# A change to a kernel

A Trainium2 kernel in raw Bass. Each change is traced through the code before it is run; then its result is given, and at the end why.

## The inputs

From the reference program:

~~~python
D_MODEL = 1024
BATCH = 1
SEQ = 2048
DEPTH = 1
D_MIX = D_MODEL
HEAD_DIM = 64
W_A = D_MIX // 4
W_B = D_MIX // 4
W_C = D_MIX - W_A - W_B
N_HEADS_A = W_A // HEAD_DIM
N_Q_HEADS = W_C // HEAD_DIM
GQA_GROUP = 4
N_KV_HEADS = N_Q_HEADS // GQA_GROUP
KV_W = N_KV_HEADS * HEAD_DIM
CHUNK = 128
CONV_WIDTH = 31
CONV_PAD = CONV_WIDTH // 2
WINDOW = 128
BLOCK = 128
N_BUCKETS = 32
MAX_DISTANCE = 128
LN_EPS = 1e-5
NEG_INF = -1e30
DEEPNORM_ALPHA = (2 * DEPTH) ** 0.25
DEEPNORM_BETA = (8 * DEPTH) ** -0.25
SPLITS = (W_A, W_A, W_A,
          W_B, W_B, W_B,
          W_C, KV_W, KV_W, W_C)
D_IN = 3 * W_A + 3 * W_B + 2 * W_C + 2 * KV_W
ATTN_WIDTH = 3 * D_MODEL // 4
N_ATTN_HEADS = ATTN_WIDTH // HEAD_DIM
CONV_WIDTH_2 = D_MODEL - ATTN_WIDTH
MIX_WIDTH = ATTN_WIDTH + CONV_WIDTH_2
IN_WIDTH = 4 * ATTN_WIDTH + 4 * CONV_WIDTH_2
CONV_K = 3
DILATED_PATTERNS = ((128, 1), (512, 4), (2048, 16))
ROPE_THETA = 10000.0
NORM_EPS = 1e-6
_drawn_inputs = setup_inputs
def setup_inputs(seed=0):
    out = dict(first_inputs(seed))
    for name, value in second_inputs(seed + 1).items():
        if name != "x":
            out[name + "_2"] = value
    return out
def setup_inputs(seed=0):
    import zlib
    import numpy as np
    out = dict(_drawn_inputs(seed))
    spreads = {}
    factors = {'gmlp_ln_g': 7.308,
     'gmlp_ln_b': 8.0,
     'b_spatial': 3.601,
     'conv_b': 8.0,
     'conv_ln_g': 6.17,
     'conv_ln_b': 8.0,
     'attn_sink': 64.0,
     'rel_bias': 3.238,
     'norm_pre_g_2': 3.735,
     'norm_post_g_2': 46.444}
    for name, (base, spread) in spreads.items():
        noise = np.random.default_rng([zlib.crc32(name.encode()), seed]).standard_normal(out[name].shape)
        drawn = base * np.exp(spread * noise) if base else spread * noise
        out[name] = __import__('jax').numpy.asarray(drawn.astype(out[name].dtype))
    for name, factor in factors.items():
        out[name] = (out[name] * factor).astype(out[name].dtype)
    return out
~~~

## The kernel

This version passes the check below. Parts that the changes do not touch are left out, as marked.

~~~python
import itertools
import concourse.bass as bass
from concourse import mybir
F32 = mybir.dt.float32
FR = mybir.dt.float32r
FH = mybir.dt.float16
BF = mybir.dt.bfloat16
ALU = mybir.AluOpType
ACT = mybir.ActivationFunctionType
S, D = 2048, 1024
NT = S // 128
NEG = -1e30
# ... lines 13 to 23 left out
    def up(self, by=1):
        self.n += by
        return self.h, by
    def at(self, k):
        return self, (self.base + k if k > 0 else 0)
# ... lines 29 to 32 left out
        self.e, self.seen = e, {}
    def wait_ge(self, sem, value):
        if self.seen.get(sem, 0) < value:
            self.seen[sem] = value
            self.e.wait_ge(sem.h, value)
def two_block_program(nc, A, out, ctx, stack):
# ... lines 39 to 43 left out
    def sem(name):
        if name not in named:
            kind = kind_of(name)
            old = spare.get(kind)
            named[name] = old.pop() if old else Sem(ctx.enter_context(nc.semaphore(f"{name}_{next(serial)}")))
            named[name].base = named[name].n
        return named[name]
# ... lines 51 to 69 left out
    def f(ap):
        return ap.bitcast(F32)
    def sb(name, shape, dt=F32, scope=ctx):
        return scope.enter_context(nc.sbuf_tensor(name, shape, dt))
    def sbs(name, n, shape, dt=F32, scope=ctx):
        return [sb(f"{name}{i}", shape, dt, scope) for i in range(n)]
# ... lines 76 to 102 left out
        for dst, src in ((ident[:], A["c_ident"]), (gT[:], A["ln_in_g"].rearrange("(t p) -> p t", p=128)),
                         (bT[:], A["ln_in_b"].rearrange("(t p) -> p t", p=128))):
# ... lines 105 to 113 left out
        for dst, src in pairs:
# ... lines 115 to 117 left out
        ins = None
# ... lines 119 to 169 left out
    def pe_dense(kind, step, g, n, wts, xh, xl, bank):
# ... lines 171 to 180 left out
        for u in range(4):
            ss = slice(512 * g + 128 * u, 512 * g + 128 * u + 128)
            ins = products(bank[:, 128 * u:128 * u + 128], lambda k: (xh[:, k, ss], xl[:, k, ss]),
# ... lines 184 to 190 left out
    def norm_stage(tag, scope, src, gain, shift, gain_ready, x_ready, late, xh, xl, keep, wts, outs, heads, ones):
# ... lines 192 to 201 left out
        if any(splits):
            hbuf, lbuf = sbs(f"{tag}sh", 2, [128, 512], FR, scope), sbs(f"{tag}sl", 2, [128, 512], FR, scope)
# ... lines 204 to 215 left out
        work = [("load", 0)]
# ... lines 217 to 229 left out
        for item in work:
# ... lines 231 to 287 left out
        def pe_program():
            for item in work:
                if item[0] == "turn":
# ... lines 291 to 293 left out
                    for k in range(8):
                        bank, before = turn_bank[g, k]
                        pe.wait_ge(*before)
                        for t in range(4):
                            ins = nc.tensor.transpose(bank[:, 128 * t:128 * t + 128], xs[t][:, 128 * k:128 * k + 128], ident[:])
# ... lines 299 to 350 left out
        def dve_bound(n):
            cols = slice(128, 256) if wts.chunks[n]["kind"] == "fv" else slice(0, 256)
# ... lines 353 to 451 left out
    def conv_stage(scope, wts, first, xh, xl):
# ... lines 453 to 463 left out
        work, taps, n_bias, n_conv, n_ug = [], [], 0, -1, -1
# ... lines 465 to 488 left out
        for at, item in enumerate(work):
# ... lines 490 to 530 left out
        def act_program():
            for at, item in enumerate(work):
                if item[0] == "conv":
# ... lines 534 to 536 left out
                    cols = slice(15 + 512 * (i % 4), 527 + 512 * (i % 4))
# ... lines 538 to 569 left out
        def dve_program():
            for at, item in enumerate(work):
                if item[0] == "conv":
                    _, c, i = item
                    cols = slice(15 + 512 * (i % 4), 527 + 512 * (i % 4))
# ... lines 575 to 598 left out
                elif item[0] == "tap" and item[3] > 0:
                    _, c, q, m = item
                    cols = slice(512 * q, 512 * q + 512)
# ... lines 602 to 614 left out
        def sp_program():
            for at, item in enumerate(work):
                if item[0] == "load":
                    wts.sp_load(item[1])
                elif item[0] in ("cg", "bg"):
                    p = plan[item]
                    sp.wait_ge(*d_si.at(p["k"]))
                    dst = natural(scg if item[0] == "cg" else sbg, 0, item[2])
# ... lines 623 to 633 left out
                elif item[0] == "bias":
# ... lines 635 to 643 left out
                    if 1 <= item[1] < 9:
# ... lines 645 to 647 left out
                        src = bass.AP(toep.tensor, h * 512, [[1, 128], [1, 384]])
# ... lines 649 to 654 left out
    def spatial_stage(scope, wts, first, xh, xl):
# ... lines 656 to 668 left out
        rows = {n: sb("row" + n, [128, 256], scope=scope) for n in ("ag", "ab", "cg", "cb")}
        work, open_ = [], [["ws", 0, 0]]
# ... lines 671 to 692 left out
        taken, used = {}, {}
# ... lines 694 to 700 left out
        for at, item in enumerate(work):
# ... lines 702 to 716 left out
        def pe_program():
            for at, item in enumerate(work):
# ... lines 719 to 724 left out
                elif item == ("ws", 0, 1):
# ... lines 726 to 728 left out
                    for h in range(4):
                        ins = nc.tensor.transpose(bank[:, 128 * h:128 * h + 128], ws[:, h, :], ident[:])
                    ins.then_inc(*p_wt.up())
                elif item[0] == "sp" and item[2] == 3:
# ... lines 733 to 736 left out
                    for h in range(4):
                        hs = slice(64 * h, 64 * h + 64)
                        ins = products(bank[:, 128 * h:128 * h + 128], lambda _: (wsh[:, h, :], wsl[:, h, :]), lambda _: (vh[:, :, hs], vl[:, :, hs]), 1)
                    ins.then_inc(*p_sp.up())
                elif item[0] == "cb" and item[2] == 1:
# ... lines 742 to 744 left out
                    for q in range(4):
                        ins = nc.tensor.transpose(bank[:, 128 * q:128 * q + 128], ycol[:, q % 2, 128 * (q // 2):128 * (q // 2) + 128], ident[:])
# ... lines 747 to 888 left out
    class OutWeights:
# ... lines 890 to 895 left out
        def cols(self, c):
# ... lines 897 to 902 left out
        def done(self, c):
# ... lines 904 to 908 left out
    def window_stage(scope, Y, wo_hi, wo_lo):
# ... lines 910 to 921 left out
        p_s, p_pt, p_o = sem("p_s"), sem("p_pt"), sem("p_o")
        a_ph, a_ex, a_sk = sem("a_ph"), sem("a_ex"), sem("a_sk")
        d_mx, d_pl, d_nm, d_y, d_ns = sem("d_mx"), sem("d_pl"), sem("d_nm"), sem("d_y"), sem("d_ns")
        g_zero, g_y, g_w = sem("g_zero"), sem("g_y"), sem("g_w")
        wo.split_by(g_w, 2)
        N = 8 * NT
        units = []
# ... lines 929 to 936 left out
        def pe_scores(u):
            x = units[u]
            n, hh, j, w = x["n"], x["h"] // 4, x["h"] % 4, x["w"]
            (bank, before), q = x["s"], qT[(n // 4) % 2][hh]
            qc, kc = slice(128 * (n % 4), 128 * (n % 4) + 128), slice(128 * x["t0"], 128 * x["t0"] + w)
# ... lines 942 to 948 left out
        def pe_turn(u):
# ... lines 950 to 953 left out
            for c in range(x["nk"]):
                ins = nc.tensor.transpose(bank[:, 128 * c:128 * c + 128], p[:, 128 * c:128 * c + 128], ident[:])
            ins.then_inc(*p_pt.up())
        def pe_gather(u):
# ... lines 958 to 966 left out
            for c in range(x["nk"]):
                pc = slice(128 * c, 128 * c + 128)
                for m, (a, part) in enumerate(((ph, 0), (ph, 1), (pl, 0))):
                    v0 = 128 * (h // 4) + 64 * part
                    ins = nc.tensor.matmul(bank[:, 64 * h:64 * h + 64], a[:, pc], vt[:, x["t0"] + c, v0:v0 + 64],
# ... lines 972 to 1065 left out
        def sp_queries(G):
            cols, buf = slice(512 * G, 512 * G + 512), qT[G % 2]
            if G >= 2:
                sp.wait_ge(*p_s.at(32 * (G - 1)))
            for hh in range(2):
                for r in range(2):
                    src = (qh, ql)[hh ^ r][:, cols].rearrange("(j h p) s -> h p j s", h=2, p=64)[hh]
                    nc.sync.dma_start(f(buf[hh][64 * r:64 * r + 64, :, :]), src).then_inc(*q_in[G % 2].up(16))
        def sp_program():
            sp_queries(0)
            for c in range(4):
                cols, ts = slice(512 * c, 512 * c + 512), slice(4 * c, 4 * c + 4)
                for g in range(2):
                    for r in range(2):
                        nc.sync.dma_start(f(kT[g][64 * r:64 * r + 64, cols]), kh[64 * g:64 * g + 64, cols]).then_inc(*k_in[c].up(16))
                    own = slice(64 * g, 64 * g + 64)
# ... lines 1082 to 1100 left out
    def project_stage(scope, Y, wo):
# ... lines 1102 to 1118 left out
        def pe_turn(n):
            for h in range(2):
# ... lines 1121 to 1123 left out
                for c in range(4):
                    src = yin[n % 3][:, 128 * c:128 * c + 128] if h == 0 else Y[:, n, 128 * c:128 * c + 128]
                    ins = nc.tensor.transpose(bank[:, 128 * c:128 * c + 128], src, ident[:])
# ... lines 1127 to 1140 left out
        def act_program():
            for n in range(NT):
                for h in range(2):
                    act.wait_ge(*p_tr.at(2 * n + h + 1))
                    act.wait_ge(*p_mm.at(2 * (n - 2)))
                    nc.scalar.activation(yt[n % 3][0][:, 4 * h:4 * h + 4, :], t_bank[n, h][0][:].rearrange("p (k s) -> p k s", k=4), ACT.Copy).then_inc(*a_yh.up())
            act.wait_ge(*d_fn.at(NT + 2))
            nc.scalar.dma_start(x1[128 * (NT - 1):S, :], xr[(NT - 1) % 5][:]).then_inc(*x_last.up(16))
        def dve_residual(n):
            dve.wait_ge(*x_in[n % 5].at(16 * (n // 5 + 1)))
            nc.vector.tensor_scalar(xr[n % 5][:], xr[n % 5][:], mu_in[:, n:n + 1], rs_in[:, n:n + 1], ALU.subtract, ALU.mult).then_inc(*d_rs.up())
        def dve_turn(n):
            for h in range(2):
                dve.wait_ge(*a_yh.at(2 * n + h + 1))
                ks = slice(4 * h, 4 * h + 4)
                nc.vector.tensor_tensor(yt[n % 3][1][:, ks, :], t_bank[n, h][0][:].rearrange("p (k s) -> p k s", k=4), f(yt[n % 3][0][:, ks, :]),
                                        ALU.subtract).then_inc(*d_yl.up())
        def dve_finish(n):
            k = n % 5
            dve.wait_ge(*g_pw.at(n + 1))
            nc.vector.tensor_scalar(xr[k][:], xr[k][:], mv[:, k, 0:1], rs[:, k:k + 1], ALU.subtract, ALU.mult).then_inc(*d_fn.up())
# ... lines 1162 to 1236 left out
    def rope_stage(scope, wts, first, xh, xl):
        begin()
        h_out, l_out, r_in, c_in = sems("sh", 2), sems("sl", 2), sems("qr", 2), sem("ld0")
        p_mm, a_q, a_qh, d_rp, d_ql = sem("p_mm"), sem("a_q"), sem("a_qh"), sem("d_rp"), sem("d_ql")
        hbuf, lbuf = sbs("s2sh", 2, [128, 512], FR, scope), sbs("s2sl", 2, [128, 512], FR, scope)
        cosT, sinT = sb("cosT", [128, S], scope=scope), sb("sinT", [128, S], scope=scope)
        qf, qr = sbs("qf", 3, [128, 512], F32, scope), sbs("qr", 2, [128, 512], F32, scope)
        bk, tiles = Banks(range(8)), []
        for n in range(6):
            dst, r0, scale = ((q2h, q2l), 256 * n, -0.125) if n < 3 else ((k2h, k2l), 256 * (n - 3), 1.0)
            for g in range(4):
                for step in range(2):
                    m = len(tiles)
                    tiles.append(dict(n=n, g=g, step=step, dst=dst, r=r0 + 128 * step, c=512 * g, scale=scale, bank=bk.take(a_q.at(m + 1))))
            wts.spent[first + n] = p_mm.at(len(tiles))
        N = len(tiles)
        def pe_program():
            for x in tiles:
# ... lines 1255 to 1258 left out
        def act_program():
            for m in range(N):
                if m >= 2:
                    act_split(m - 2)
                x = tiles[m]
                act.wait_ge(*p_mm.at(m + 1))
                act.wait_ge(*d_ql.at(m - 2))
# ... lines 1266 to 1276 stand in the diff
                c, q, r = x["c"], qf[m % 3], qr[m % 2]
                dve.wait_ge(*a_q.at(m + 1))
                dve.wait_ge(*r_in[m % 2].at(64 * (m // 2 + 1)))
                dve.wait_ge(*c_in.at(32))
                nc.vector.tensor_tensor(q[:], q[:], cosT[:, c:c + 512], ALU.mult).then_inc(*d_rp.up())
                nc.vector.tensor_tensor(r[:], r[:], sinT[:, c:c + 512], ALU.mult).then_inc(*d_rp.up())
                dve.wait_ge(*d_rp.now())
# ... lines 1284 to 1290 stand in the diff
        def sp_store(m):
            x = tiles[m]
            dh, dl = (d[x["r"]:x["r"] + 128, x["c"]:x["c"] + 512] for d in x["dst"])
            sp.wait_ge(*a_qh.at(m + 1))
            nc.sync.dma_start(dh, f(hbuf[m % 2][:])).then_inc(*h_out[m % 2].up(16))
            sp.wait_ge(*d_ql.at(m + 1))
            nc.sync.dma_start(dl, f(lbuf[m % 2][:])).then_inc(*l_out[m % 2].up(16))
        def sp_program():
            nc.sync.dma_start(cosT[:], A["c_cos"]).then_inc(*c_in.up(16))
            nc.sync.dma_start(sinT[:], A["c_sin"]).then_inc(*c_in.up(16))
            for m in range(N):
# ... lines 1302 to 1307 left out
                for p in range(0, 128, 32):
                    nc.sync.dma_start(qr[m % 2][p:p + 32, :], qf[m % 3][p ^ 32:(p ^ 32) + 32, :]).then_inc(*r_in[m % 2].up(16))
            sp_store(N - 2)
            sp_store(N - 1)
# ... lines 1312 to 1316 left out
    def gate_stage(scope, wts, first, xh, xl):
# ... lines 1318 to 1322 left out
        fbuf, tbuf = sbs("s3s", 3, [128, 512], F32, scope), sbs("s3st", 2, [128, 512], F32, scope)
        hbuf, lbuf = sbs("s3sh", 2, [128, 512], FR, scope), sbs("s3sl", 2, [128, 512], FR, scope)
        uin, acc = sb("uin", [128, S + 2], scope=scope), sb("acc2", [128, S], scope=scope)
        kinds = (("hc", 0), ("bg", 0), ("gate", 0), ("hc", 1), ("bg", 1), ("gate", 1), ("gate", 2))
        bk, tiles, t_n, t_free = Banks(range(8)), [], 0, [(p_mm, 0)] * 2
        count = dict.fromkeys(("ha", "hd", "ba", "bt", "gate"), 0)
        for n, (what, c) in enumerate(kinds):
            for g in range(4):
                for kind, step in STEPS[wts.chunks[first + n]["kind"]]:
# ... lines 1332 to 1336 left out
                    x = dict(n=n, what=key, c=c, g=g, kind=kind, step=step, i=i, k=k, mm=len(tiles) + 1, bank=bk.take(freed))
# ... lines 1338 to 1341 left out
                    tiles.append(x)
            wts.spent[first + n] = p_mm.at(len(tiles))
# ... lines 1344 to 1349 left out
        def act_program():
            for x in tiles:
                bank, what, k = x["bank"][0], x["what"], x["k"]
                if what == "ha":
# ... lines 1354 to 1356 left out
                    nc.scalar.activation(uin[:, s:s + 512], bank[:], ACT.Copy).then_inc(*a_hc.up())
                elif what in ("bt", "gate"):
# ... lines 1359 to 1361 left out
                    if what == "bt":
# ... lines 1363 to 1365 left out
                        nc.scalar.activation(hbuf[(k - 1) % 2][:], tbuf[x["t"]][:], ACT.Copy).then_inc(*a_bh.up())
        def dve_program():
            for x in tiles:
# ... lines 1369 to 1373 left out
                elif what == "hd":
# ... lines 1375 to 1377 left out
                    if x["i"] == 7:
# ... lines 1379 to 1382 left out
                        nc.vector.tensor_scalar(acc[:], uin[:, 0:S], cw2[:, c, 0:1], None, ALU.mult).then_inc(*d_cv.up())
                        for m in range(1, 3):
                            dve.wait_ge(*d_cv.now())
                            nc.vector.scalar_tensor_tensor(acc[:], uin[:, m:m + S], cw2[:, c, m:m + 1], acc[:], ALU.mult, ALU.add).then_inc(*d_cv.up())
# ... lines 1387 to 1390 left out
                elif what == "bt":
                    tb, hb, lb = tbuf[x["t"]], hbuf[(k - 1) % 2], lbuf[(k - 1) % 2]
# ... lines 1393 to 1399 left out
                    nc.vector.scalar_tensor_tensor(lb[:], tb[:], 1.0, f(hb[:]), ALU.mult, ALU.subtract).then_inc(*d_bl.up())
# ... lines 1401 to 1407 left out
        def sp_program():
            for m, x in enumerate(tiles):
# ... lines 1410 to 1412 left out
                if x["what"] == "bt":
                    s, b = slice(512 * (x["i"] % 4), 512 * (x["i"] % 4) + 512), (k - 1) % 2
                    sp.wait_ge(*a_bh.at(k))
                    nc.sync.dma_start(c2h[128 * c:128 * c + 128, s], f(hbuf[b][:])).then_inc(*h_out[b].up(16))
                    sp.wait_ge(*d_bl.at(k))
                    nc.sync.dma_start(c2l[128 * c:128 * c + 128, s], f(lbuf[b][:])).then_inc(*l_out[b].up(16))
# ... lines 1419 to 1424 left out
        dve_program()
        act_program()
        pe_program()
    def dilated_stage(late_scope, out_dst):
        begin()
        kept = sbs("kept", 2, [128, NT, PW], F32, late_scope)
        cm, gt = sbs("cm", 2, [128, 4, 2, PW], F32, late_scope), sbs("gt", 2, [128, 4, 128], F32, late_scope)
# ... lines 1432 to 1438 stand in the diff
        pth, ptl = sbs("p2h", 3, [128, 512], FH, scope), sbs("p2l", 3, [128, 512], FH, scope)
        mask2 = sb("mask2", [128, 256], scope=scope)
        m_in, qk_in, q0_in, v_in, o_out = sem("ld0"), sems("qk", 2), sems("qk0", 4), sems("v2", 2), sems("ob", 4)
        cm_in, g_in, yp, yo = sems("cm", 2), sems("gt", 2), sems("yp", 2), sems("yo", 2)
# ... lines 1443 to 1449 stand in the diff
        for n, (j, d) in enumerate(pairs):
            nb = NT // d
            for g in range(16):
# ... lines 1453 to 1458 stand in the diff
            t = len(mixes)
            mixes.append(dict(j=j, q=quarter, final=final, by=by, t=t))
            mixing.append([t, [None] * delay + ["A"] + [None] * (3 if j < 5 else 0) + list("BCDEFG")])
        def mix_on(most, list_):
            for entry in mixing[:most]:
                part_ = entry[1].pop(0)
                if part_:
                    list_.append(("mix", entry[0], part_))
                if part_ == "G":
                    mixed[mixes[entry[0]]["j"], mixes[entry[0]]["q"]] = entry[0]
                if not entry[1]:
                    mixing.remove(entry)
# ... lines 1471 to 1476 stand in the diff
                work.append(("turn", s - 4))
            if 0 <= s - 1 < N:
                work.append(("exps", s - 1))
            if 0 <= s - 4 < N:
                work.append(("rest", s - 4))
            if 0 <= s - 6 < N:
                work.append(("gather", s - 6))
                x = units[s - 6]
                j, d, g = x["j"], x["d"], x["g"]
                if g == 15 and d == 16 and j < 5:
                    for quarter in range(4):
                        mix(j, quarter, quarter == 3, 9 * quarter, "pool", work)
                if j == 5 and d == 1 and g % 4 == 3:
                    mix(j, g // 4, False, 0, "pool" if g == 3 else "dve", work)
        for s in range(N):
# ... lines 1492 to 1501 left out
            if (g + 16 * PATTERNS.index(d) if d < 16 else 0) >= 8 and g % 2 == 0 and loading:
                work.append(loading.pop(0))
        for s in range(N, N + 6):
# ... lines 1505 to 1525 left out
        after, mix_n, stored, y_n = {}, {"pool": 0, "dve": 0}, {}, {"pool": [0, 0], "dve": [0, 0]}
        mix_order, min_n, act_n = {}, 0, 0
        OPS = {"B": 3, "D": 5, "F": 4, "G": 6}
        for item in work + later:
# ... lines 1530 to 1549 left out
            elif item[0] == "mix":
                m, part_ = mixes[item[1]], item[2]
# ... lines 1552 to 1560 left out
                if part_ == "G":
                    y_n[m["by"]][m["slot"]] += 16
                    stored[item[1]] = (yp if m["by"] == "pool" else yo)[m["slot"]].at(y_n[m["by"]][m["slot"]])
# ... lines 1564 to 1573 left out
        def own_rows(m):
            n = next(n for n, p in enumerate(pairs) if p == (m["j"], 1))
            return 16 * n + (15 if m["j"] < 5 else 4 * m["q"] + 3)
        def mix_views(m):
            c, k = cm[m["slot"]], m["slot"]
            src = [kept[m["j"] % 2][:, 4 * m["q"]:4 * m["q"] + 4, :], c[:, :, 0, :], c[:, :, 1, :]]
            heads = [x[:, :, 0:130].rearrange("p t (h c) -> p t h c", h=2) for x in src]
            return src, heads, ce[k][:, 3], [ce[k][:, n] for n in range(3)], cd[k]
        def mix_ops(eng, e, m, part_, done):
            src, heads, M, E, cdk = mix_views(m)
            t = m["t"]
            if part_ == "B":
                eng.wait_ge(*d_min.at(2 * m["min"]))
                for n in range(3):
                    e.tensor_tensor(E[n], M, src[n][:, :, 130:132], ALU.subtract).then_inc(*done.up())
            elif part_ == "D":
                eng.wait_ge(*a_mix.at(m["min"]))
                for n in range(3):
                    e.tensor_tensor(cdk[:, n], E[n], heads[n][:, :, :, 64], ALU.mult).then_inc(*done.up())
                eng.wait_ge(*done.now())
                e.tensor_tensor(M, cdk[:, 0], cdk[:, 1], ALU.add).then_inc(*done.up())
                eng.wait_ge(*done.now())
                e.tensor_tensor(M, M, cdk[:, 2], ALU.add).then_inc(*done.up())
            elif part_ == "F":
                eng.wait_ge(*d_rec.at(m["min"]))
                e.tensor_scalar(M, M, vback[:, 1 + m["j"] // 2:2 + m["j"] // 2], None, ALU.mult).then_inc(*done.up())
                eng.wait_ge(*done.now())
                for n in range(3):
                    e.tensor_tensor(cdk[:, n], E[n], M, ALU.mult).then_inc(*done.up())
            elif part_ == "G":
                eng.wait_ge(*done.now())
                V = [h[:, :, :, 0:64] for h in heads]
                for n in range(3):
                    e.tensor_tensor(V[n], V[n], cdk[:, n].unsqueeze(3).to_broadcast([128, 4, 2, 64]), ALU.mult).then_inc(*done.up())
                eng.wait_ge(*done.now())
                e.tensor_tensor(V[0], V[0], V[1], ALU.add).then_inc(*done.up())
                eng.wait_ge(*done.now())
                e.tensor_tensor(V[0], V[0], V[2], ALU.add).then_inc(*done.up())
                gv = gt[m["slot"]][:].rearrange("p t (h c) -> p t h c", h=2)
                eng.wait_ge(*done.now())
                eng.wait_ge(*g_in[m["slot"]].at(16 * (m["k"] // 2 + 1)))
# ... lines 1615 to 1624 stand in the diff
                        pe.wait_ge(*q0_in[c].at(160))
                else:
# ... lines 1627 to 1638 stand in the diff
                w, p = x["w"], pr[u % 4]
                bank, before = x["t"]
                pe.wait_ge(*before)
                pe.wait_ge(*a_ex.at(2 * u + 2))
                for hh in range(2):
                    for c in range(x["nk"]):
                        ins = nc.tensor.transpose(bank[:, w * hh + 128 * c:w * hh + 128 * c + 128], p[:, hh, 128 * c:128 * c + 128], ident[:])
                ins.then_inc(*p_pt.up())
            elif item[0] == "gather":
                u, x = item[1], units[item[1]]
                w, nk, vt = x["w"], x["nk"], vr[x["n"] % 2]
# ... lines 1650 to 1656 left out
                for hh in range(2):
                    c0 = 130 * (x["g"] % 2) + 65 * hh
                    for c in range(nk):
                        pc = slice(w * hh + 128 * c, w * hh + 128 * c + 128)
                        for m, (a, v_at, n) in enumerate(((ph, 0, 65), (ph, 66, 64), (pl, 0, 65))):
                            vc = slice(VW * hh + v_at, VW * hh + v_at + n)
                            ins = nc.tensor.matmul(bank[:, c0:c0 + n], a[:, pc], vt[:, x["v0"] + c, vc],
                                                   start=c == 0 and m == 0, stop=c == nk - 1 and m == 2)
                ins.then_inc(*p_o.up())
        def act_unit(item):
            if item[0] == "turn":
                u, x = item[1], units[item[1]]
                act.wait_ge(*p_pt.at(u + 1))
                act.wait_ge(*p_o.at(u - 2))
                nc.scalar.activation(pth[u % 3][:, 0:2 * x["w"]], x["t"][0][:, 0:2 * x["w"]], ACT.Copy, scale=PSCALE).then_inc(*a_ph.up())
            elif item[0] == "exps":
                u, x = item[1], units[item[1]]
# ... lines 1674 to 1676 left out
                for hh in range(2):
                    nc.scalar.activation(pr[u % 4][:, hh, 0:w], sm[u % 3][:, hh, 0:w], ACT.Exp, bias=row[:, 130 + hh:131 + hh], scale=-1.0).then_inc(*a_ex.up())
            elif item[0] == "gather":
                u, x = item[1], units[item[1]]
                if x["g"] % 2 == 1 and x["row_by"]:
                    act.wait_ge(*p_o.at(u + 1))
                    act.wait_ge(*before_row(x))
                    nc.scalar.activation(rows_of(x), x["o"][0][:, 0:260].rearrange("p (g c) -> p g c", g=2), ACT.Copy).then_inc(*a_row.up())
            elif item[0] == "mix" and item[2] == "C":
                m = mixes[item[1]]
                act.wait_ge(*after[item[1], "B"])
                nc.scalar.activation(ce[m["slot"]][:, 0:3], ce[m["slot"]][:, 0:3], ACT.Exp).then_inc(*a_mix.up())
        def dve_unit(item):
            if item[0] == "scores":
                u, x = item[1], units[item[1]]
                w, row = x["w"], row_of(x)
                dve.wait_ge(*p_s.at(u + 1))
                dve.wait_ge(*a_ex.at(2 * (u - 2)))
# ... lines 1695 to 1701 stand in the diff
                w = 2 * x["w"]
                dve.wait_ge(*a_ph.at(u + 1))
                nc.vector.scalar_tensor_tensor(ptl[u % 3][:, 0:w], x["t"][0][:, 0:w], PSCALE, pth[u % 3][:, 0:w], ALU.mult, ALU.subtract).then_inc(*d_pl.up())
            elif item[0] == "gather":
                u, x = item[1], units[item[1]]
                if x["g"] % 2 == 1 and not x["row_by"]:
                    dve.wait_ge(*p_o.at(u + 1))
                    dve.wait_ge(*before_row(x))
                    nc.vector.tensor_copy(rows_of(x), x["o"][0][:, 0:260].rearrange("p (g c) -> p g c", g=2)).then_inc(*d_row.up())
            elif item[0] == "mix":
                m, part_ = mixes[item[1]], item[2]
                src, _, M, _, _ = mix_views(m)
                if part_ == "B":
                    dve.wait_ge(*cm_in[m["slot"]].at(32 * (m["k"] // 2 + 1)))
                    for token in units[own_rows(m)]["rows"]:
# ... lines 1717 to 1720 left out
                    nc.vector.tensor_tensor(M, src[0][:, :, 130:132], src[1][:, :, 130:132], ALU.min).then_inc(*d_min.up())
                    dve.wait_ge(*d_min.now())
                    nc.vector.tensor_tensor(M, M, src[2][:, :, 130:132], ALU.min).then_inc(*d_min.up())
                elif part_ == "E":
                    dve.wait_ge(*after[item[1], "D"])
                    nc.vector.reciprocal(M, M).then_inc(*d_rec.up())
# ... lines 1727 to 1733 stand in the diff
                    if item[2] == "G":
                        pool.wait_ge(*after[item[1], "G"])
                        nc.gpsimd.dma_start(mix_dst(m), gt[m["slot"]][:]).then_inc(*yp[m["slot"]].up(16))
        def sp_unit(item):
            if item[0] == "pair":
                _, j, parts, k = item
# ... lines 1740 to 1755 stand in the diff
                nb, c = NT // d, 2 * VW * j
                if n >= 2:
                    sp.wait_ge(*p_o.at(16 * (n - 1)))
                if d == 16:
                    nc.sync.dma_start(vr[n % 2][:], v23.rearrange("(p r) c -> p r c", r=16)[:, :, c:c + 2 * VW]).then_inc(*v_in[n % 2].up(16))
                else:
# ... lines 1762 to 1766 left out
            elif item[0] == "gather":
                u, x = item[1], units[item[1]]
                j, d, g = x["j"], x["d"], x["g"]
                if g % 4 == 3 and d > 1:
                    p = part[PATTERNS.index(d) - 1][j]
                    dst = (p.rearrange("(b p r) c -> r p b c", p=128, r=4)[g // 4] if d == 4 else
                           p.rearrange("(p r) c -> p r c", r=16)[:, g - 3:g + 1, :])
                    for token in x["rows"]:
                        sp.wait_ge(*token)
                    sp.wait_ge(*d_mx.at(2 * u + 2))
                    nc.sync.dma_start(dst, ob[x["ob"] % 4][:]).then_inc(*o_out[x["ob"] % 4].up(16))
            elif item[0] == "mix" and item[2] == "A":
                m = mixes[item[1]]
                j, q, k, slot = m["j"], m["q"], m["k"], m["slot"]
                rows = slice(512 * q, 512 * q + 512)
# ... lines 1782 to 1785 left out
                for n in range(2):
                    nc.sync.dma_start(cm[slot][:, :, n, :], part[n][j][rows, :].rearrange("(t p) c -> p t c", p=128)).then_inc(*cm_in[slot].up(16))
                if k >= 2:
                    sp.wait_ge(*stored[mix_order[k - 2]])
                nc.sync.dma_start(gt[slot][:], sg2[rows, 128 * j:128 * j + 128].rearrange("(t p) c -> p t c", p=128)).then_inc(*g_in[slot].up(16))
            elif item[0] == "mix" and item[2] == "G" and mixes[item[1]]["by"] == "dve":
                m = mixes[item[1]]
# ... lines 1793 to 1801 stand in the diff
            for item in work:
                program(item)
        wait_all(hand_over([g_mix, *yp, *cm_in, *g_in]))
        scope.__exit__(None, None, None)
        with stack() as sc:
            wp.hi, wp.lo = (sb("wp" + n, [128, 8, D], FR, sc) for n in "hl")
            yn = sbs("yn", 3, [128, 768], F32, sc)
            yt = [[sb(f"y2t{n}{i}", [128, 8, 128], FR, sc) for n in "hl"] for i in range(3)]
            pg = sb("pg2", [128, D], scope=sc)
            xr, ybuf = sbs("x2r", 3, [128, D], F32, sc), sbs("yo", 3, [128, D], F32, sc)
# ... lines 1812 to 1822 left out
            def pe_out(item):
                if item[0] == "turn_out":
                    n = item[1]
                    for h, (k0, k) in enumerate(((0, 4), (4, 2))):
# ... lines 1827 to 1829 left out
                        for c in range(k):
                            ins = nc.tensor.transpose(bank[:, 128 * c:128 * c + 128], yn[n % 3][:, 128 * (k0 + c):128 * (k0 + c) + 128], ident[:])
                        ins.then_inc(*p_tr.up())
                elif item[0] == "project":
# ... lines 1834 to 1837 left out
                    for h in range(2):
                        bank, before = m_bank[n, h]
                        pe.wait_ge(*before)
                        pe.wait_ge(*wp.done(1 if h == 0 else 3))
                        cs = slice(512 * h, 512 * h + 512)
                        products(bank[:], lambda c: (yh[:, c, :], yl[:, c, :]), lambda c: (wp.hi[:, c, cs], wp.lo[:, c, cs]), 8).then_inc(*p_mm.up())
            def act_out(item):
                if item[0] == "split":
                    c = item[1]
                    act.wait_ge(*wp.landed(c))
                    nc.scalar.activation(wp.hi[:, :, wp.cols(c)], wp.raw[c % 2][:], ACT.Copy).then_inc(*a_wp.up())
                elif item[0] == "turn_out":
                    n = item[1]
                    for h, (k0, k) in enumerate(((0, 4), (4, 2))):
                        act.wait_ge(*p_tr.at(2 * n + h + 1))
                        act.wait_ge(*p_mm.at(2 * (n - 2)))
                        nc.scalar.activation(yt[n % 3][0][:, k0:k0 + k, :], t_bank[n, h][0][:, 0:128 * k].rearrange("p (k s) -> p k s", k=k), ACT.Copy).then_inc(*a_yh.up())
# ... lines 1855 to 1861 left out
            def dve_out(item):
                if item[0] == "split":
                    c = item[1]
                    dve.wait_ge(*a_wp.at(c + 1))
                    nc.vector.tensor_tensor(wp.lo[:, :, wp.cols(c)], wp.raw[c % 2][:], f(wp.hi[:, :, wp.cols(c)]), ALU.subtract).then_inc(*d_wp.up())
                elif item[0] == "turn_out":
                    n = item[1]
                    for h, (k0, k) in enumerate(((0, 4), (4, 2))):
                        dve.wait_ge(*a_yh.at(2 * n + h + 1))
                        nc.vector.tensor_tensor(yt[n % 3][1][:, k0:k0 + k, :], t_bank[n, h][0][:, 0:128 * k].rearrange("p (k s) -> p k s", k=k),
                                                f(yt[n % 3][0][:, k0:k0 + k, :]), ALU.subtract).then_inc(*d_yl.up())
# ... lines 1873 to 1900 left out
            def sp_out(item):
                if item[0] == "fetch":
                    n = item[1]
                    rows = slice(128 * n, 128 * n + 128)
                    sp.wait_ge(*p_tr.at(2 * (n - 2)))
                    for j in range(6):
                        sp.wait_ge(*stored[mixed[j, n // 4]])
                    nc.sync.dma_start(yn[n % 3][:], y2[rows, :]).then_inc(*n_in[n % 3].up(16))
                    sp.wait_ge(*p_mm.at(2 * (n - 2)))
                    for dst, src in zip(yt[n % 3], (c2h, c2l)):
                        nc.sync.dma_start(f(dst[:, 6:8, :]), src[:, rows].rearrange("(c p) s -> p c s", p=128)).then_inc(*t_in[n % 3].up(16))
                    sp.wait_ge(*g_y2.at(n - 2))
                    nc.sync.dma_start(xr[n % 3][:], x1[rows, :]).then_inc(*x_in[n % 3].up(16))
# ... lines 1914 to 1945 left out
    q2h, q2l = scratch("q2h", [768, S]), scratch("q2l", [768, S])
    k2h, k2l = scratch("k2h", [768, S]), scratch("k2l", [768, S])
# ... lines 1948 to 1952 left out
    def chunk(kind, cols, fast=False, scale=1.0):
# ... lines 1954 to 1961 left out
    def keys_or_values(i):
        if i < 4:
            cols = slice(512 * i, 512 * i + 512)
            return kh[:, cols], kl[:, cols]
        return v3[512 * (i - 4):512 * (i - 4) + 512, :].rearrange("(u p) c -> p u c", p=128)
    def queries(p0):
        def dst(i):
# ... lines 1969 to 1983 left out
    with stack() as s1:
        Y = sb("Y", [128, NT, 512], scope=s1)
# ... lines 1986 to 2050 left out
~~~

## The check

Each version is built for the chip and then run in the instruction-level simulator with its race detector on. The run must end, and the outputs must be finite and agree with the reference within bounds. A version can fail by a data race, a semaphore race, a deadlock, NaN or inf, wrong values, a read of memory that it has not written, or a refusal by the build. The simulator fills memory that was never written with NaN and refuses most reads of bytes that still belong to an earlier tile.

## Change 1, to the kernel above

~~~diff
--- before.py
+++ after.py
@@ -1266,11 +1266,15 @@
                 nc.scalar.activation(qf[m % 3][:], x["bank"][0][:], ACT.Copy, scale=x["scale"]).then_inc(*a_q.up())
             act_split(N - 2)
             act_split(N - 1)
+        def stored(m, x):
+            return x[:].rearrange("p (r a) -> p r a", r=16) if tiles[m]["n"] >= 3 else x[:]
+        def taken(m, x):
+            return x[:].rearrange("p (a r) -> p r a", r=16) if tiles[m]["n"] >= 3 else x[:]
         def act_split(m):
             act.wait_ge(*d_rp.at(3 * m + 3))
             act.wait_ge(*h_out[m % 2].at(16 * (m // 2)))
             act.wait_ge(*d_ql.at(m - 1))
-            nc.scalar.activation(hbuf[m % 2][:], qf[m % 3][:], ACT.Copy).then_inc(*a_qh.up())
+            nc.scalar.activation(stored(m, hbuf[m % 2]), taken(m, qf[m % 3]), ACT.Copy).then_inc(*a_qh.up())
         def dve_program():
             for m in range(N):
                 x = tiles[m]
@@ -1284,7 +1288,7 @@
                 nc.vector.tensor_tensor(q[:], q[:], r[:], ALU.add).then_inc(*d_rp.up())
                 dve.wait_ge(*a_qh.at(m + 1))
                 dve.wait_ge(*l_out[m % 2].at(16 * (m // 2)))
-                nc.vector.scalar_tensor_tensor(lbuf[m % 2][:], q[:], 1.0, f(hbuf[m % 2][:]), ALU.mult, ALU.subtract).then_inc(*d_ql.up())
+                nc.vector.scalar_tensor_tensor(stored(m, lbuf[m % 2]), taken(m, q), 1.0, f(stored(m, hbuf[m % 2])), ALU.mult, ALU.subtract).then_inc(*d_ql.up())
         def pool_program():
             for n in range(6):
                 wts.pool_split(first + n + 1)
@@ -1432,7 +1436,8 @@
         ce, cd = sbs("ce", 2, [128, 4, 4, 2], F32, late_scope), sbs("cd", 2, [128, 4, 4, 2], F32, late_scope)
         wp = OutWeights("wp", late_scope, A["w_out_2"], 256, 2, None, None)
         scope = stack().__enter__()
-        qk = [[sb(f"qk{n}{i}", [128, S], FR, scope) for n in ("qA", "qB", "kA", "kB", "lA", "lB")] for i in range(2)]
+        qn, qs = sbs("qn", 2, [128, 2, S], FR, scope), sbs("qs", 6, [128, 2, 2, 128], FR, scope)
+        kk = [[sb(f"qk{n}{i}", [128, S], FR, scope) for n in ("kA", "kB", "lA", "lB")] for i in range(2)]
         vr = sbs("v2", 2, [128, 16, 2 * VW], FH, scope)
         ob = sbs("ob", 4, [128, 4, PW], F32, scope)
         sm, pr = sbs("s2m", 3, [128, 2, 256], F32, scope), sbs("p2r", 4, [128, 2, 256], F32, scope)
@@ -1443,7 +1448,7 @@
         p_s, p_pt, p_o = sem("p_s"), sem("p_pt"), sem("p_o")
         a_ph, a_ex, a_row, a_mix = sem("a_ph"), sem("a_ex"), sem("a_row"), sem("a_mix")
         d_mx, d_pl, d_row, d_min, d_rec, d_mix = (sem("d_" + n) for n in ("mx", "pl", "row", "min", "rec", "mix"))
-        g_zero, g_mix = sem("g_zero"), sem("g_mix")
+        g_zero, g_mix, g_qs = sem("g_zero"), sem("g_mix"), sem("g_qs")
         pairs = [(j, d) for j in range(6) for d in (PATTERNS if j < 5 else PATTERNS[::-1])]
         N = 16 * len(pairs)
         units = []
@@ -1453,6 +1458,9 @@
                 r, b = g // nb, g % nb
                 nk = 2 if b else 1
                 units.append(dict(n=n, j=j, d=d, g=g, r=r, b=b, nk=nk, w=128 * nk, v0=r * nb + b - nk + 1))
+        copies = [u for u in range(N) if units[u]["d"] > 1 and units[u]["g"] % 2 == 0]
+        for c, u in enumerate(copies):
+            units[u]["copy"] = units[u + 1]["copy"] = c
         work, later, mixing, n_mix = [], [], [], 0
         mixes, mixed = [], {}
         def mix(j, quarter, final, delay, by, list_):
@@ -1471,6 +1479,8 @@
         pair_parts, loading = [], []
         work += [("pair", 0, 4, k) for k in range(10)] + [("values", 0)] + [("pair", 0, 4, k) for k in range(10, 40)]
         def step(s):
+            if s + 8 in copies:
+                work.append(("queries", copies.index(s + 8)))
             if s < N:
                 work.append(("scores", s))
             if 0 <= s - 4 < N:
@@ -1615,10 +1625,22 @@
                 e.tensor_tensor(gv, V[0], gv, ALU.mult).then_inc(*done.up())
         def mix_dst(m):
             return y2[512 * m["q"]:512 * m["q"] + 512, 128 * m["j"]:128 * m["j"] + 128].rearrange("(t p) c -> p t c", p=128)
+        def keys_of(x, k):
+            d, r, b, nk = x["d"], x["r"], x["b"], x["nk"]
+            if d == 16:
+                return k[:].rearrange("p (g r a) -> p r g a", g=4, r=16)[:, r]
+            if d == 4:
+                return k[:].rearrange("p (g i r a) -> p r i g a", g=4, i=4, r=4)[:, r, :, b - nk + 1:b + 1]
+            at = [512 * (c // 4) + 8 * (c % 4) for c in (b - nk + 1, b)]
+            return bass.AP(k, at[0], [[S, 128], [32, 16], [at[1] - at[0], nk], [1, 8]] if nk > 1 else [[S, 128], [32, 16], [1, 8]])
+        def in_order(x, t):
+            return t if x["d"] == 16 else t.rearrange("p (a r) -> p r a", r=16 // x["d"])
+        def as_scored(x, t):
+            return t if x["d"] == 16 else t.rearrange("p (r a) -> p r a", r=16 // x["d"])
         def pe_unit(item):
             if item[0] == "scores":
                 u, x = item[1], units[item[1]]
-                j, d, w, buf = x["j"], x["d"], x["w"], qk[x["j"] % 2]
+                j, d, w, b, q, buf = x["j"], x["d"], x["w"], x["b"], qn[x["j"] % 2], kk[x["j"] % 2]
                 bank, before = x["s"]
                 if j == 0:
                     for c in range(x["g"] // 4 + 1 if d == 1 else 4):
@@ -1627,12 +1649,13 @@
                     pe.wait_ge(*qk_in[j % 2].at(160 * ((j + 1) // 2)))
                 pe.wait_ge(*g_zero.at(4))
                 pe.wait_ge(*before)
-                q0, k0 = x["r"] + d * 128 * x["b"], x["r"] + d * 128 * (x["b"] - x["nk"] + 1)
-                qc, kc = slice(q0, q0 + d * 127 + 1, d), slice(k0, k0 + d * (w - 1) + 1, d)
+                if d > 1:
+                    pe.wait_ge(*g_qs.at(x["copy"] + 1))
                 for hh in range(2):
                     dst = bank[:, 256 * hh:256 * hh + w]
-                    nc.tensor.matmul(dst, buf[hh][:, qc], buf[2 + hh][:, kc], start=True, stop=False)
-                    ins = nc.tensor.matmul(dst, buf[hh][:, qc], buf[4 + hh][:, kc], start=False, stop=True)
+                    qx = q[:, hh, 128 * b:128 * b + 128] if d == 1 else qs[x["copy"] % 6][:, hh, x["g"] % 2, :]
+                    nc.tensor.matmul(dst, qx, keys_of(x, buf[hh]), start=True, stop=False)
+                    ins = nc.tensor.matmul(dst, qx, keys_of(x, buf[2 + hh]), start=False, stop=True)
                 ins.then_inc(*p_s.up())
             elif item[0] == "turn":
                 u, x = item[1], units[item[1]]
@@ -1695,7 +1718,8 @@
                 dve.wait_ge(*before_row(x))
                 dve.wait_ge(*m_in.at(16))
                 for hh in range(2):
-                    nc.vector.tensor_tensor_reduce(sm[u % 3][:, hh, 0:w], x["s"][0][:, 256 * hh:256 * hh + w], mask2[:, 256 - w:256], 1.0, -NEG,
+                    nc.vector.tensor_tensor_reduce(in_order(x, sm[u % 3][:, hh, 0:w]), as_scored(x, x["s"][0][:, 256 * hh:256 * hh + w]),
+                                                   in_order(x, mask2[:, 256 - w:256]), 1.0, -NEG,
                                                    ALU.add, ALU.min, row[:, 130 + hh:131 + hh]).then_inc(*d_mx.up())
             elif item[0] == "rest":
                 u, x = item[1], units[item[1]]
@@ -1727,7 +1751,21 @@
                 if m["by"] == "dve" and part_ in OPS:
                     mix_ops(dve, nc.vector, m, part_, d_mix)
         def pool_unit(item):
-            if item[0] == "mix":
+            if item[0] == "queries":
+                c, x = item[1], units[copies[item[1]]]
+                j, d, r, b = x["j"], x["d"], x["r"], x["b"]
+                if j == 0:
+                    for i in range(4):
+                        pool.wait_ge(*q0_in[i].at(160))
+                else:
+                    pool.wait_ge(*qk_in[j % 2].at(160 * ((j + 1) // 2)))
+                pool.wait_ge(*g_zero.at(4))
+                if c >= 6:
+                    pool.wait_ge(*p_s.at(copies[c - 6] + 2))
+                src = (qn[j % 2][:].rearrange("p h (b m r) -> p r h b m", b=4, r=4)[:, r, :, b:b + 2] if d == 4 else
+                       qn[j % 2][:].rearrange("p h (m r) -> p h r m", r=16)[:, :, r:r + 2])
+                nc.gpsimd.tensor_copy(qs[c % 6][:], src).then_inc(*g_qs.up())
+            elif item[0] == "mix":
                 m = mixes[item[1]]
                 if m["by"] == "pool" and item[2] in OPS:
                     mix_ops(pool, nc.gpsimd, m, item[2], g_mix)
@@ -1740,16 +1778,16 @@
                 c, hh, part_ = k // 10, k % 10 // 5, k % 5
                 cols = slice(S // parts * c, S // parts * c + S // parts)
                 done = q0_in[c] if parts > 1 else qk_in[j % 2]
-                rows, own, buf = slice(128 * j + 64 * hh, 128 * j + 64 * hh + 64), slice(64 * hh, 64 * hh + 64), qk[j % 2]
+                rows, own, buf = slice(128 * j + 64 * hh, 128 * j + 64 * hh + 64), slice(64 * hh, 64 * hh + 64), kk[j % 2]
                 half = slice(64 * (part_ // 2), 64 * (part_ // 2) + 64)
                 if j >= 2:
                     sp.wait_ge(*p_s.at(48 * (j - 1)))
                 if part_ == 4:
-                    nc.sync.dma_start(f(buf[4 + hh][own, cols]), k2l[rows, cols]).then_inc(*done.up(16))
+                    nc.sync.dma_start(f(buf[2 + hh][own, cols]), k2l[rows, cols]).then_inc(*done.up(16))
                 elif part_ % 2 == 0:
-                    nc.sync.dma_start(f(buf[hh][half, cols]), (q2h, q2l)[hh ^ (part_ // 2)][rows, cols]).then_inc(*done.up(16))
+                    nc.sync.dma_start(f(qn[j % 2][half, hh, cols]), (q2h, q2l)[hh ^ (part_ // 2)][rows, cols]).then_inc(*done.up(16))
                 else:
-                    nc.sync.dma_start(f(buf[2 + hh][half, cols]), k2h[rows, cols]).then_inc(*done.up(16))
+                    nc.sync.dma_start(f(buf[hh][half, cols]), k2h[rows, cols]).then_inc(*done.up(16))
             elif item[0] == "values":
                 n = item[1]
                 j, d = pairs[n]
@@ -1793,9 +1831,9 @@
                 sp.wait_ge(*after[item[1], "G"])
                 nc.sync.dma_start(mix_dst(m), gt[m["slot"]][:]).then_inc(*yo[m["slot"]].up(16))
         def pool_zeros():
-            for buf in qk:
+            for buf in kk:
                 for hh in range(2):
-                    nc.gpsimd.memset(f(buf[4 + hh][64 - 64 * hh:128 - 64 * hh, :]), 0.0).then_inc(*g_zero.up())
+                    nc.gpsimd.memset(f(buf[2 + hh][64 - 64 * hh:128 - 64 * hh, :]), 0.0).then_inc(*g_zero.up())
         nc.sync.dma_start(mask2[:], A["c_mask2"]).then_inc(*m_in.up(16))
         pool_zeros()
         for program in (sp_unit, pool_unit, dve_unit, act_unit, pe_unit):
~~~

### Trace

1. The hunks in order.
- Rope: `stored` and `taken` are added. The `hbuf`/`lbuf` writes for key tiles (`n >= 3`) become permuted 3-D views.
- Buffers: `qk` (12 × [128, 2048]) becomes `qn` (2 × [128, 2, S]), `kk` (8 × [128, S]) and `qs` (6 × [128, 2, 2, 128]).
- Semaphore `g_qs` is added, along with the list `copies` and a work item `("queries", c)` eight steps ahead.
- `keys_of`, `in_order` and `as_scored` are added. The score matmuls take new operands and a `g_qs` wait.
- `tensor_tensor_reduce` gets permuted views.
- Pool copies queries. The pair loads and the zeroing go to the renamed buffers.

2. Rope views. `stored` gives out[r, a] at 32r + a, and `taken` reads q at 16a + r, both [128, 16, 32]. Element 0 goes to 0, element 1 to 32 and element 511 (a = 31, r = 15) to 511. The low part uses `taken(m, q)` against `f(stored(m, hbuf))`, so positions match. The helpers are defined before either program is called. The waits on `d_rp`, `h_out`, `a_qh` and `l_out` are untouched, and the same bytes are covered. `sp_store` still sends the whole 512 columns. Tiles 24 to 47 are therefore permuted inside each 512-column chunk, and queries are not.

3. Does `keys_of` pick the right tokens for d = 16? A unit has nb = 1, b = 0, w = 128. `(g r a)` at r gives 512g + 32r + a, holding token 512g + 16a + r = 16(32g + a) + r. Order (g, a) is natural order 32g + a, and `in_order`/`as_scored` leave these as they are. They agree.

4. d = 4. Position 512g + 128i + 32r + a holds token 512g + 16a + 4i + r, in-class index 128g + 4a + i. The slice is [i 4, g nk, a 32]. `as_scored` splits w into r = 4 outer and 32·nk inner; `in_order` places it at 4(32g' + a) + i. For b = 1, g' = 1, a = 0, i = 2, the score column is 2·64 + 32 = 160 and the natural index is 4·32 + 2 = 130 = 128 + 2. They agree.

5. d = 1. Block c starts at 512(c//4) + 8(c%4), with dims [32, 16], [step, nk], [1, 8]. Token 16a' + r of the block sits at 32r + 8(c%4) + a'. For b = 4, `at` = [24, 512], step 488; the last element is 512 + 480 + 7 = 999, inside chunk 1. For b = 15, `at` = [1552, 1560], and the last is 1560 + 480 + 7 = 2047, in bounds. For b = 0, nk = 1 and `at[0]` is 0. The score order (r, block, a') maps to 16(8·block + a') + r, as `in_order` with r = 16 does.

6. Are the operands legal? The partition step is S, exactly one row of a [128, S] tensor, which the Trainium skill requires in its SBUF page. The largest moving operand has the partition and three free dims, within the 4-D layout named there. Output counts are 128 or 256 fp32, within one 2 KiB bank. The kernel already gives `vh[:, :, hs]`, two free dims, against a flat bank slice. `k` is a tensor handle, passed where the other hand-built pattern passes `toep.tensor`. The VectorE instruction has one PSUM input, and the mask and output are in SBUF. Pool copies SBUF to SBUF, never PSUM.

7. Query copies. For d = 4, g even makes b 0 or 2. The view is r fixed, [h 2, blocks b..b+1, m 128], token 512b + 4m + r. For d = 16 it is [h 2, residues r..r+1, m 128]. Both match `qs` [2, 2, 128], and the matmul reads `[:, hh, x["g"] % 2, :]`. Unit 17 (d = 4, g = 1) reads block 1 of copy 0, written for r = 0, b = 0. For d = 1, `q[:, hh, 128b:...]` comes straight from `qn`.

8. Who fills `qn` and `kk`? Parts 0 and 2 write `qn[half, hh]`, parts 1 and 3 write both halves of `kk[hh]`, and part 4 writes the own half of `kk[2 + hh]`. The other half is zeroed: 2 buffers × 2 = 4 increments, matching `g_zero.at(4)`. No unwritten row remains. For j = 0, d = 1, unit g waits for chunks up to g//4, and the keys reach only those chunks because the permutation stays inside 512 columns.

9. Does each copy wait for its source? For j = 0, all four `q0_in` reach 160. Later, `qk_in[j % 2].at(160 * ((j + 1) // 2))`: j = 1 gives 160, j = 2 gives 160 on the first use of index 0, j = 5 gives 480. These are PE's own thresholds.

10. Is the `qs` slot reused too soon? There are 96 copies. Copy 6 is for unit 28 and waits `p_s.at(16 + 2)`, so units 16 and 17 are done. The increment sits on the last matmul, and matmuls complete in program order. PE waits `g_qs.at(copy + 1)`, and Pool is the only producer.

11. Can SP overwrite `qn` while Pool reads it? The pair load for j = 2 waits `p_s.at(48)`. Every copy of j = 0 precedes a score unit of j = 0 through `g_qs`, so Pool → PE → SP orders it. The same chain orders Pool's `qk_in` wait before the increments of j + 2.

12. Could Pool and PE lock? PE now depends on Pool, whose queue also carries mix work. The copy for unit u is listed at step u − 8. In a run of d > 1 units it waits for unit u − 11, listed at step u − 11, which is earlier. At the start of d = 4 for a later j, say unit 64, copy 16 waits on `copies[10] + 2` = 38, also earlier. Unit 240 (j = 5, d = 16) has its copy at step 232. Its pair load becomes eligible from g = 8 of d = 1, and twelve even-g openings cover ten parts before d = 16. Pool mix parts wait on parts B to F and on `g_in` from item A, all listed before them or in the same item. The final unit-5 mixes follow the last copy. Each visible wait points backwards in `work` or to the same item. Lines 1530 to 1549, which scan `work`, are left out.

13. Space. The old 96 KiB is `qn` 32 + `kk` 64 = 96 now, and `qs` adds 12 KiB. With PW 132 and VW near 132, `kept` is about 16.5, `cm` 8.25, `gt` 4, `wp.raw` about 16, `vr` 16.5, `ob` 8.25, `sm` 6, `pr` 8, `pth`/`ptl` 6 and the mask 1. That is near 199 KiB against about 208 usable. The globals are left out. An exact total cannot be formed.

14. Neighbours on Pool: a copy shares no bytes with `ce`, `cd`, `cm` or `kept`. The memsets precede it with a wait. `pool_zeros` already writes this scope from Pool, so `qs` needs no different entry ordering.

15. Weighing. The riskiest new access is Pool's write of `qs[c % 6]` over a slot PE has read, closed by `pool.wait_ge(*p_s.at(copies[c - 6] + 2))`. The three key orders agree with the reduction views. What remains is the SBUF total and the builder's acceptance of the hand-built pattern. The forecast is a pass.

Verdict before the run: it passes the check (chance of passing: 82 in 100).

### Result

The version passed the check. It also gave the right result on a Trainium2 chip.

## Why change 1 passed

A near version failed with a data race:

~~~text
RaceCondition: Serialization hazard (Pool instruction with Q7 core 0 writing SBUF partitions 64-79 then Pool instruction with Q7 core 4 writing SBUF partitions 64-79): the earlier instruction is Pool instruction #233 and engine Pool is only synchronized with Pool instructions through #230 when the current instruction issues; two Q7 cores both reading, or both writing, the same 16 SBUF partitions at the same time can corrupt data and hang the Pool engine (seen on trn2 hardware). Make the Pool engine wait for the earlier instruction's completion before it issues the current one.
Earlier instruction:
[cut]
~~~

From that version to this one:

~~~diff
--- before.py
+++ after.py
@@ -1760,4 +1760,5 @@
                 else:
                     pool.wait_ge(*qk_in[j % 2].at(160 * ((j + 1) // 2)))
+                pool.wait_ge(*g_zero.at(4))
                 if c >= 6:
                     pool.wait_ge(*p_s.at(copies[c - 6] + 2))
~~~

The easiest place to break is Pool itself. `pool_zeros` ends just before `pool_unit` starts, and its `memset` over partitions 64 to 127 counts Q7 cores from its own start, so core 0 writes 64-79. The new `nc.gpsimd.tensor_copy(qs[c % 6][:], src)` starts at partition 0, so core 4 writes 64-79. The bytes differ (`kk` against `qs`), but with no wait between them two cores can work on the same 16 partitions at once.

The rule comes from the message: Pool must wait for the earlier instruction's completion. The Trainium skill's GPSIMD page supports the background, that consecutive Pool instructions are no barrier between cores.

`pool.wait_ge(*g_zero.at(4))` in the `"queries"` branch waits for all four memsets. The near version differs only by lacking it. Its message has core 0, then core 4, both writing 64-79, with Pool synchronized only through #230 while the earlier instruction is #233. That is likely the second buffer's `hh == 0` memset against the first copy; the message names neither line. PE's own `g_zero` wait does not hold Pool back. Copies and mixes all start at partition 0, so they keep one core map.

The trace in hindsight. The forecast was right. Recounted: 96 copies, copy 6 for unit 28 waiting for 18 score units, indices 999 and 2047, 12 KiB for `qs`. Step 14 touches the deciding line with "The memsets precede it with a wait", but checks shared bytes and never compares start partitions or core maps. Step 15 ranks the `p_s` slot reuse as riskiest, while the near version failed on the `g_zero` wait. Step 13 rested on assumed `PW`, `VW` and `wp.raw` sizes and unprinted globals; step 12 on left-out lines. The result settles the space total, the hand-built pattern and the absence of deadlock.

To carry over. When a Pool compute instruction is added after Pool instructions with another start partition, count the Q7 cores from each start and find a completion wait between them, even if they share no bytes.
